# A change to a kernel

A Trainium2 kernel in raw Bass. Each change is traced through the code before it is run; then its result is given, and at the end why.

## The inputs

From the reference program:

~~~python
D_MODEL = 1024
BATCH = 1
SEQ = 512
DEPTH = 2
H_A = 8
D_A = 64
H_I = 4
D_I = 64
TOPK_MAX = 256
H_B = 4
D_B = 64
D_FF = 2816
CONV_W = 3
PLE_DIM = 256
ROPE_THETA = 10000.0
Q_BLOCK = 128
EPS = 1e-6
W_A = H_A * D_A
W_B = H_B * 2 * D_B
N_IN = W_A + D_A + D_A + H_I * D_I + D_I + H_I + 2 * (H_B * 2 * D_B) + W_B + 2 * D_MODEL
DEPTH_2 = 1
CHUNK = 64
N_PREV_CHUNKS = 8
BAND = (N_PREV_CHUNKS + 1) * CHUNK
HEAD_DIM = 64
N_HEADS_ATTN = 8
N_HEADS_RWKV = 8
D_ATTN = N_HEADS_ATTN * HEAD_DIM
D_RWKV = N_HEADS_RWKV * HEAD_DIM
REL_CLIP = 128
DECAY_LORA = 64
AAA_LORA = 64
MV_LORA = 32
GATE_LORA = 160
N_GROUPS = 4
EXPERTS_PER_GROUP = 8
N_EXPERTS = N_GROUPS * EXPERTS_PER_GROUP
TOP_K_IN_GROUP = 2
D_EXPERT = 256
D_PLE = 256
DEEPNORM_ALPHA = (2 * DEPTH_2) ** 0.25
DEEPNORM_BETA = (8 * DEPTH_2) ** -0.25
LN_EPS = 1e-5
GN_EPS = 64e-5
NEG_INF = -1e30
Q0 = 0
K0 = D_ATTN
V0 = 2 * D_ATTN
RW0 = 3 * D_ATTN
RW_COLS = 3 * D_RWKV + DECAY_LORA + AAA_LORA + GATE_LORA
def setup_inputs(seed=0):
    out = dict(first_inputs(seed))
    for name, value in second_inputs(seed + 1).items():
        if name != "x":
            out[name + "_2"] = value
    return out
def setup_inputs(seed=0):
    import zlib
    import numpy as np
    out = dict(_drawn_inputs(seed))
    spreads = {}
    factors = {'g_qa': 5.098,
     'g_ka': 5.593,
     'lam_q1': 2.971,
     'lam_k2': 2.721,
     'g_ple_norm': 3.547,
     'rel_bias_2': 44.139,
     'decay_up_2': 6.228,
     'aaa_base_2': 8.0,
     'k_k_2': 200.0,
     'k_a_2': 8.0,
     'r_k_2': 3.493,
     'gn_g_2': 30.923,
     'gn_b_2': 78.153,
     'router_grp_bias_2': 6.672,
     'router_exp_bias_2': 22.042}
    for name, (base, spread) in spreads.items():
        noise = np.random.default_rng([zlib.crc32(name.encode()), seed]).standard_normal(out[name].shape)
        drawn = base * np.exp(spread * noise) if base else spread * noise
        out[name] = __import__('jax').numpy.asarray(drawn.astype(out[name].dtype))
    for name, factor in factors.items():
        out[name] = (out[name] * factor).astype(out[name].dtype)
    return out
~~~

## The kernel

This version passes the check below. Parts that the changes do not touch are left out, as marked.

~~~python
import math
from contextlib import ExitStack
import numpy as np
import concourse.bass as bass
from concourse import mybir
F32 = mybir.dt.float32
F32R = mybir.dt.float32r
ALU = mybir.AluOpType
ACT = mybir.ActivationFunctionType
AX = mybir.AxisListType
T = 512
D = 1024
KT = 8
NEG = -1.0e30
GONE = -3.0e38
EPS = 1e-6
LN_EPS = 1e-5
GN_EPS = 64e-5
ALPHA = 2.0 ** 0.25
BLK = 2048
# ... lines 21 to 26 stand in the diff
    parts = {}
    out = []
    at = 0
    def put(name, a):
        nonlocal at
        a = np.asarray(a, np.float32).reshape(128, -1)
        parts[name] = (at, at + a.shape[1])
        at += a.shape[1]
        out.append(a)
    p = np.arange(128)
    put("ident", np.eye(128))
    put("ones", np.ones((128, 128)))
    put("blk", (p[:, None] // 64) == (p[None, :] // 64))
    swap = (p // 64) * 64 + (p % 64 + 32) % 64
    put("rot", (p[:, None] == swap[None, :]))
    inv = (np.float32(1) / np.power(np.float32(10000), np.arange(0, 64, 2, dtype=np.float32) / np.float32(64))).astype(np.float32)
    ang = (np.arange(T, dtype=np.float32)[:, None] * inv[None, :]).astype(np.float64).T
    cos, sin = np.cos(ang)[p % 32], np.sin(ang)[p % 32]
    put("cos", cos)
    put("sin", np.where((p % 64 < 32)[:, None], -sin, sin))
    x = np.arange(T)
# ... lines 48 to 80 left out
class Queue:
# ... lines 82 to 85 left out
    def w(self, *tickets):
        for t in tickets:
            if t is None:
                continue
            if isinstance(t, list):
                self.w(*t)
                continue
            sem, name, value = t
            if self.seen.get(name, 0) < value:
                self.engine.wait_ge(sem, value)
                self.seen[name] = value
    def inc(self, ins):
        self.count += 1
        ins.then_inc(self.sem, 1)
        return (self.sem, self.name, self.count)
    def last(self):
        return (self.sem, self.name, self.count) if self.count else None
# ... lines 103 to 105 left out
        self.free = []
class Pool:
    def __init__(self, aps):
        self.slots = [Slot(a) for a in aps]
    def get(self):
        assert self.slots, "no slot is free"
        return self.slots.pop(0)
    def put(self, slot, *tickets):
        slot.free = list(tickets)
        self.slots.append(slot)
def program(nc, A, out, sizes, cparts, stop=None, dbg=None):
# ... lines 117 to 119 left out
    with ctx:
# ... lines 121 to 125 left out
        P = Queue(pe, sem("s_pe"), "pe")
        V = Queue(dve, sem("s_dve"), "dve")
        S = Queue(act, sem("s_act"), "act")
        G = Queue(pool, sem("s_pool"), "pool")
        Y = Queue(sync, None, "sync")
        class Dma:
            def __init__(self, name):
                self.sem, self.name, self.n = sem(name), name, 0
            def start(self, queue, dst, src):
                self.n += 16
                queue.engine.dma_start(dst, src).then_inc(self.sem, 16)
                return (self.sem, self.name, self.n)
        hT = sb("hT", [128, KT, T])
        XH = sb("XH", [128, KT, T], F32R)
        XL = sb("XL", [128, KT, T], F32R)
        raw = sb("raw", [128, 2, BLK])
        wh = sb("wh", [128, 3, BLK], F32R)
        wl = sb("wl", [128, 3, BLK], F32R)
        cst = sb("cst", [128, n_const])
        sml = sb("sml", [128, n_small])
        NAR = 15120
        base = (nc.sbuf_base + 31) // 32 * 32
        ar = sb("arena", [128, NAR])
        rounded = nc.alloc_sbuf_tensor_at("arena_rounded", [128, NAR], F32R, offset=base)
# ... lines 150 to 155 stand in the diff
        xtok = nc.dram_tensor("xtok", (T, D), F32, kind="Internal").ap()
        ytok = nc.dram_tensor("ytok", (2 * T, D), F32, kind="Internal").ap()
        scr = sb("scr", [128, 9, T])
        tiny = sb("tiny", [128, 256])
        weight = tiny[:, 0:8]
        def C(name):
            a, b = cparts[name]
            return cst[:, a:b]
        def K(name, j=None):
            a, b = sp[name]
            return sml[:, a:b] if j is None else sml[:, a + j:a + j + 1]
        banks = Pool([ctx.enter_context(nc.psum_tensor(f"bank{i}", [128, T], F32))[:, :] for i in range(8)])
        scratch = Pool([scr[:, i, :] for i in range(9)])
        def everything():
            return [P.last(), V.last(), S.last(), G.last()]
        d_c, d_s, d_x = Dma("d_c"), Dma("d_s"), Dma("d_x")
        t_c = d_c.start(Y, cst[:, :], A["consts"])
        t_s = d_s.start(Y, sml[:, :], A["small"])
        t_x = d_x.start(Y, hT[:, :, :], A["xT"])
        for q in (P, V, S, G):
            q.w(t_c, t_s, t_x)
        d_raw = [Dma(f"d_raw{i}") for i in range(2)]
        class Stream:
# ... lines 179 to 185 left out
            def load(self):
# ... lines 187 to 189 left out
                if n >= 2:
                    Y.w(*self.split_t[n - 2])
                k = sizes[n]
                self.raw_t.append(d_raw[n % 2].start(Y, raw[:, n % 2, 0:k], A["W"][n, :, 0:k]))
# ... lines 194 to 210 left out
            def next(self, n_cols):
                n = self.used
                self.used += 1
                while self.split <= n:
                    self.cut()
                P.w(*self.split_t[n])
                k = sizes[n]
                return [x[:, n % 3, 0:k].rearrange("p (k n) -> p k n", n=n_cols) for x in (wh, wl)]
            def finished(self, ticket):
                self.done[self.used - 1] = ticket
                while self.split < self.used + 2:
                    if self.split >= len(sizes) or (self.split >= 3 and self.split - 3 not in self.done):
                        break
                    self.cut()
        stream = Stream()
        for _ in range(2):
            stream.load()
        bg = []
        def background(n):
            while n and bg:
                if next(bg[0], None) is None:
                    bg.pop(0)
                n -= 1
        later = []
        def settle(n):
            while n and later:
# ... lines 237 to 249 stand in the diff
            n = len(ks)
            for i, (k, xh, xl, *ready) in enumerate(ks):
                P.w(*(ready or [x_ready[k] if ks is xk else None]))
                a, z = first and i == 0, last and i == n - 1
                pe.matmul(ps, h[:, k, c0:c1], xh, start=a, stop=False)
                pe.matmul(ps, h[:, k, c0:c1], xl, start=False, stop=False)
                mm = pe.matmul(ps, l[:, k, c0:c1], xh, start=False, stop=z)
            return P.inc(mm)
        def linear(n_cols, ks, evac, step=3):
            w = stream.next(n_cols)
            got = []
            for i in range((n_cols + 127) // 128):
                m = min(128, n_cols - 128 * i)
                b = banks.get()
                P.w(*b.free)
                t = products(b.ap[0:m, :], w, None, ks, 128 * i, 128 * i + m, True, True)
                got.append((b, t))
            stream.finished(t)
            for i, (b, t) in enumerate(got):
                evac(i, b, t)
            settle(3)
            background(step)
        def natural(n_cols, evac):
            h, l = stream.next(n_cols)
            got = []
            for ti in range(4):
                b = banks.get()
                P.w(*b.free)
                tt = slice(128 * ti, 128 * ti + 128)
                for k in range(KT):
                    P.w(x_ready[k])
                    pe.matmul(b.ap[:, 0:n_cols], XH[:, k, tt], h[:, k, :], start=k == 0, stop=False)
                    pe.matmul(b.ap[:, 0:n_cols], XL[:, k, tt], h[:, k, :], start=False, stop=False)
                    mm = pe.matmul(b.ap[:, 0:n_cols], XH[:, k, tt], l[:, k, :], start=False, stop=k == KT - 1)
                got.append((b, P.inc(mm)))
            stream.finished(got[-1][1])
# ... lines 286 to 289 left out
        xk = [(k, XH[:, k, :], XL[:, k, :]) for k in range(KT)]
        x_ready = [None] * KT
        def tz(a, b=None):
            return tiny[:, a:a + 1] if b is None else tiny[:, a:b]
        cols = [0]
        def tiny4():
            cols[0] = (cols[0] + 1) % 16
            return 160 + 4 * cols[0]
        class Running:
            def __init__(self, square=True):
                self.square, self.acc, self.t = square, None, None
            def add(self, src, *ready):
                if self.acc is None:
# ... lines 303 to 362 left out
        def rms(gain, run):
# ... lines 364 to 371 left out
            for k in range(KT + 1):
                if k < KT:
# ... lines 374 to 380 left out
                if k:
                    u, tu_, th = us[k - 1]
                    V.w(tu_, th)
                    x_ready[k - 1] = V.inc(dve.tensor_tensor(XL[:, k - 1, :], u.ap, XH[:, k - 1, :].bitcast(F32),
                                                             ALU.subtract))
                    scratch.put(u, x_ready[k - 1], th)
            banks.put(b, tu)
            return fence
        def layer_norm(g, b_, j, run, split=True):
# ... lines 390 to 401 left out
            for k in range(KT):
# ... lines 403 to 407 left out
                for ti in range(4):
                    mm = pe.matmul(b2.ap[:, ti:ti + 1], s.ap[:, 128 * ti:128 * ti + 128], C("ones")[:, 0:1],
                                   start=k == 0 and ti == 0, stop=k == KT - 1,
# ... lines 411 to 418 left out
            for k in range(KT + 1):
                if k < KT:
# ... lines 421 to 431 left out
                if k:
                    u, tn_, th = us[k - 1]
                    if split:
                        V.w(tn_, th)
                        x_ready[k - 1] = V.inc(dve.tensor_tensor(XL[:, k - 1, :], hT[:, k - 1, :],
# ... lines 437 to 440 left out
        def rope(dst, t_dst, scale=None):
# ... lines 442 to 453 left out
            if scale is not None:
                sb_, ts = scale
                V.w(ts, t3)
# ... lines 457 to 459 left out
        class HeadNorm:
# ... lines 461 to 465 left out
            def add(self, dst, gain, b, t):
# ... lines 467 to 469 left out
                ts = S.inc(act.activation(s.ap, b.ap, ACT.Square))
                V.w(ts)
                td = V.inc(dve.tensor_scalar(dst, b.ap, K(gain, 0), None, ALU.mult))
                banks.put(b, ts, td)
                P.w(ts)
                a, _ = cparts["hsel"]
# ... lines 476 to 479 left out
            def close(self, put):
# ... lines 481 to 490 left out
                a, _ = cparts["hbr"]
# ... lines 492 to 549 left out
            t = P.inc(mm)
            scratch.put(o, t)
            yield True
            if finish:
                yield from finish(acc[0], t)
        def A_(off, n):
            return ar[:, off:off + n]
        def A3(off, k, n=T):
            return ar[:, off:off + k * n].rearrange("p (k n) -> p k n", n=n)
        def evac_add(n0, run=None):
            def f(i, b, t):
                V.w(t)
                t = V.inc(dve.tensor_tensor(hT[:, n0 + i, :], b.ap, hT[:, n0 + i, :], ALU.add))
                banks.put(b, t)
                if run:
                    run.add(hT[:, n0 + i, :], t)
            return f
        def dump(src, *tickets):
            d = Dma("d_dump")
# ... lines 569 to 590 stand in the diff
                for i in range(2):
                    for which, X in ((0, XA), (1, XB)):
                        b = banks.get()
                        P.w(*b.free)
                        t = products(b.ap, w, None, [(4 * which + k, X[0][:, k, :], X[1][:, k, :]) for k in range(4)],
                                     128 * i, 128 * i + 128, True, True)
                        done.append((i, which, b, t))
                stream.finished(t)
                for i, which, b, t in done:
                    s, ts = sg[which, i]
                    o = mixf[:, 2 * j + i, :]
                    V.w(t, ts)
                    if which == 0:
                        t0 = V.inc(dve.tensor_tensor(o, b.ap, s.ap, ALU.mult))
                        banks.put(b, t0)
                        scratch.put(s, t0)
                    else:
                        t1 = V.inc(dve.tensor_tensor(s.ap, b.ap, s.ap, ALU.mult))
                        banks.put(b, t1)
# ... lines 610 to 615 left out
            for k in range(KT):
                x_ready[k] = split_x(XH[:, k, :], XL[:, k, :], mixf[:, k, :], t2)
        def first_layer(li, run, run_out):
# ... lines 619 to 646 left out
                def f(b, t):
                    V.w(t)
                    td = V.inc(dve.tensor_copy(dst, b.ap))
                    banks.put(b, td)
                    def turn():
                        ready[name] = rope(dst, td)
                        yield True
                    later.append(turn())
                return f
            hk = HeadNorm(1)
            linear(256, xk, lambda i, b, t: keep(A_(KI, 512), "ki")(b, t) if i == 0 else keep(A_(QI, 512), "qi0")(b, t))
            linear(256, xk, lambda i, b, t: keep(A_(QI + 512, 512), "qi1")(b, t) if i == 0
# ... lines 659 to 712 left out
            for j in range(2):
                linear(256, xk, lambda i, b, t, j=j: hn.add(A_(QA + 512 * (2 * j + i), 512), f"gqa{li}", b, t), 8)
# ... lines 715 to 717 left out
            for j in range(2):
                linear(256, xk, lambda i, b, t, j=j: hn.add(A_(QB + 512 * (2 * j + i), 512), f"gqb{li}", b, t), 8)
            later.append(hn.close(tqb.__setitem__))
            hn = HeadNorm(4)
            for j in range(2):
                linear(256, xk, lambda i, b, t, j=j: hn.add(A_(KB + 512 * (2 * j + i), 512), f"gkb{li}", b, t), 8)
# ... lines 724 to 727 left out
                def f(ti, b, t):
                    V.w(t)
                    td = V.inc(dve.tensor_copy(vb[:, ti, c0:c0 + 256], b.ap[:, 0:256]))
                    banks.put(b, td)
                    tvb.append(td)
# ... lines 733 to 735 left out
            obh = arr_r[:, 0:2048].rearrange("p (k n) -> p k n", n=T)
            obl = arr_r[:, OBL:OBL + 2048].rearrange("p (k n) -> p k n", n=T)
# ... lines 738 to 742 left out
            last = {}
            def diff_head(ti, h, acc):
# ... lines 745 to 753 left out
                while two:
                    two = [g for g in two if next(g, None) is not None]
                    last["qk"] = P.last()
# ... lines 757 to 782 left out
                ts = S.inc(act.activation(s.ap, acc.ap, ACT.Copy))
                tq = S.inc(act.activation(q.ap, acc.ap, ACT.Square))
                banks.put(acc, tq)
                yield True
                b, t = total(q, tq)
                yield True
                r, t = inverse_root(b, t, 1.0 / 128, EPS)
                V.w(t, ts)
                t = V.inc(dve.scalar_tensor_tensor(out=s.ap, in0=s.ap, scalar=K(f"gsub{li}", 0), in1=r.ap,
                                                   op0=ALU.mult, op1=ALU.mult))
                scratch.put(r, t)
                V.w(t)
                t = V.inc(dve.tensor_scalar(s.ap, s.ap, 1.0 - lam_init, None, ALU.mult))
                yield True
                s3 = s.ap.rearrange("p (h n) -> p h n", h=4)
                tt = slice(128 * ti, 128 * ti + 128)
                last["ob"] = split_x(obh[:, :, tt], obl[:, :, tt], s3, t)
                scratch.put(s, last["ob"])
            jobs = []
# ... lines 802 to 808 stand in the diff
            S.w(last["qk"])
            V.w(last["qk"])
            P.w(ready["wv", 3])
            def keep_oa(ti):
                def f(acc, t):
                    a3 = acc.ap.rearrange("p (h n) -> p h n", h=4)
                    tt = slice(128 * ti, 128 * ti + 128)
                    last["oa"] = split_x(oah[:, :, tt], oal[:, :, tt], a3, t)
                    banks.put(acc, last["oa"])
                    yield True
                return f
            def out_of(h):
                r0 = 64 * (h % 2)
                return lambda b: b.ap[r0:r0 + 64, 128 * (h // 2):128 * (h // 2) + 128]
            jobs = []
            for ti in range(4):
                n = 128 * (ti + 1)
                mask = C("causal")[:, 512 - n:512] if ti == 0 else mb[:, ti, 0:n]
                acc = []
                for h in range(8):
                    r0 = 64 * (h % 2)
                    jobs.append(attend(A_(QA + 512 * (h // 2), 512)[r0:r0 + 64, 128 * ti:128 * ti + 128],
# ... lines 831 to 837 stand in the diff
            for j in range(4):
                linear(256, xk, evac_add(2 * j, run))
            if stop == f"mix{li}":
                return
            rms(f"gffn{li}", run)
            run = Running()
            f0 = 0
            for c in FCH:
                uh = arr_r[:, 0:4096].rearrange("p (k n) -> p k n", n=T)
                ul = arr_r[:, 4096:8192].rearrange("p (k n) -> p k n", n=T)
                fence = [P.last()]
                S.w(*fence)
                V.w(*fence)
                ready_u = {}
                for j in range(0, c, 2):
                    conv = {}
                    def evac_conv(which, j=j):
                        def f(i, b, t):
                            fi = f0 + j + i + 22 * which
                            s = scratch.get()
                            S.w(t, *s.free)
                            t0 = S.inc(act.activation(s.ap, b.ap, ACT.Identity, scale=K(f"cw2{li}", fi),
                                                      bias=K(f"cb{li}", fi)))
                            V.w(t0, t)
                            t1 = V.inc(dve.scalar_tensor_tensor(out=s.ap[:, 1:T], in0=b.ap[:, 0:T - 1],
                                                                scalar=K(f"cw1{li}", fi), in1=s.ap[:, 1:T],
                                                                op0=ALU.mult, op1=ALU.add))
                            V.w(t1)
                            t2 = V.inc(dve.scalar_tensor_tensor(out=s.ap[:, 2:T], in0=b.ap[:, 0:T - 2],
                                                                scalar=K(f"cw0{li}", fi), in1=s.ap[:, 2:T],
                                                                op0=ALU.mult, op1=ALU.add))
                            banks.put(b, t0, t2)
                            if which == 0:
                                S.w(t2)
                                t2 = S.inc(act.activation(s.ap, s.ap, ACT.Gelu_apprx_tanh))
                                conv[i] = (s, t2)
                            else:
                                g, tg = conv[i]
                                V.w(t2, tg)
                                t3 = V.inc(dve.tensor_tensor(s.ap, s.ap, g.ap, ALU.mult))
                                scratch.put(g, t3)
                                t4 = split_x(uh[:, j + i, :], ul[:, j + i, :], s.ap, t3)
                                scratch.put(s, t4)
                                ready_u[j + i] = t4
                        return f
                    linear(256, xk, evac_conv(0))
                    linear(256, xk, evac_conv(1))
                ku = [(k, uh[:, k, :], ul[:, k, :], ready_u[k]) for k in range(c)]
                for j in range(4):
                    linear(256, ku, evac_add(2 * j, run if c == FCH[-1] and f0 + c == 22 else None))
# ... lines 888 to 890 left out
            Y.w(*rms(f"gple{li}", run))
            pt = A3(0, 2)
            ph = arr_r[:, 1024:2048].rearrange("p (k n) -> p k n", n=T)
            pl = arr_r[:, 2048:3072].rearrange("p (k n) -> p k n", n=T)
            pp = A3(4096, 8)
            t = d_p.start(Y, pt, A["pT"][li])
# ... lines 897 to 900 left out
            for j in range(4):
                def f(i, b, t, j=j):
                    s = scratch.get()
                    S.w(t, *s.free)
                    ts = S.inc(act.activation(s.ap, b.ap, ACT.Sigmoid))
                    banks.put(b, ts)
                    V.w(ts)
                    t1 = V.inc(dve.tensor_tensor(s.ap, s.ap, pp[:, 2 * j + i, :], ALU.mult))
                    V.w(t1)
                    t1 = V.inc(dve.tensor_tensor(hT[:, 2 * j + i, :], hT[:, 2 * j + i, :], s.ap, ALU.add))
                    scratch.put(s, t1)
                    run_out.add(hT[:, 2 * j + i, :], t1)
                linear(256, xk, f)
        def embed(ph, pl, pp):
            w = stream.next(1024)
            for i in range(8):
# ... lines 917 to 920 left out
                if i == 7:
                    stream.finished(t)
# ... lines 923 to 927 left out
        d_p = Dma("d_p")
        run = Running()
        for k in range(KT):
# ... lines 931 to 945 left out
        for q in (V, S, P, Y):
# ... lines 947 to 949 left out
        d_b = Dma("d_b")
        t_b = d_b.start(Y, ar[:, BI:BI + 4096], A["bias"])
# ... lines 952 to 956 left out
        Y.w(*fence)
        t_hs = d_sp.start(Y, hsave, hT[:, :, :])
        rdy = {}
        def evac_to(dst, name):
            def f(i, b, t):
                S.w(t)
                rdy[name, i] = S.inc(act.activation(dst(i), b.ap, ACT.Copy))
                banks.put(b, rdy[name, i])
            return f
        for name, off in (("q", QO), ("k", KO)):
            for j in range(2):
                linear(256, xk, evac_to(lambda i, off=off, j=j: A_(off + 512 * (2 * j + i), 512), (name, j)))
        vn = A3(VO, 4)
        def evac_vn(c0):
            def f(ti, b, t):
                S.w(t)
                rdy["v"] = S.inc(act.activation(vn[:, ti, c0:c0 + 256], b.ap[:, 0:256], ACT.Copy))
                banks.put(b, rdy["v"])
# ... lines 975 to 980 left out
        last = {}
        def keep_ya(ti):
            def f(acc, t):
                S.w(t)
                last["ya"] = S.inc(act.activation(ya[:, :, 128 * ti:128 * ti + 128],
                                                  acc.ap.rearrange("p (h n) -> p h n", h=4), ACT.Copy))
                banks.put(acc, last["ya"])
                yield True
# ... lines 989 to 992 left out
        jobs = []
        for ti in range(4):
            n = 128 * (ti + 1)
            acc = []
            for h in range(8):
                r0 = 64 * (h % 2)
                j, i = divmod(h // 2, 2)
                jobs.append(attend(A_(QO + 512 * (h // 2), 512)[r0:r0 + 64, 128 * ti:128 * ti + 128],
# ... lines 1001 to 1004 left out
        units(jobs)
        Y.w(last["ya"])
        t_ys = d_sp2.start(Y, ysave, ya)
# ... lines 1008 to 1016 left out
        def mixed(dst, b, t, col, rows=128):
# ... lines 1018 to 1020 left out
            t1 = V.inc(dve.scalar_tensor_tensor(out=dst[:, 1:T], in0=b.ap[0:rows, 0:T - 1], scalar=K("mu", col)[0:rows, :],
                                                in1=dst[:, 1:T], op0=ALU.mult, op1=ALU.add))
            banks.put(b, t1)
            return t1
        def evac_lo(i, b, t):
# ... lines 1026 to 1029 left out
            else:
                t = mixed(GD[:, 0, :], b, t, 13)
                S.w(t)
                rdy["gd"] = S.inc(act.activation(GD[:, 0, :], GD[:, 0, :], ACT.Sigmoid))
        def evac_g1(i, b, t):
            t = mixed(GD[0:32, 1, :], b, t, 14, 32)
            S.w(t)
            rdy["gd"] = S.inc(act.activation(GD[0:32, 1, :], GD[0:32, 1, :], ACT.Sigmoid))
        linear(256, xk, evac_lo)
        linear(32, xk, evac_g1)
# ... lines 1040 to 1053 left out
        d_l = [Dma(f"d_l{i}") for i in range(2)]
        out_t = []
        def recurrence(j):
# ... lines 1057 to 1063 left out
            YT = Bt
# ... lines 1065 to 1070 left out
            Y.w(*lora.free)
            t_l = d_l[j % 2].start(Y, lora.ap[:, 0:384], A["lora"][j])
# ... lines 1073 to 1076 left out
            linear(256, xk, evac_rk)
            linear(128, xk, lambda i, b, t: rk.__setitem__(2, mixed(vT, b, t, 8 + j)))
            yield True
            def low_rank(r0, r1, dst, base):
# ... lines 1081 to 1085 left out
                t = S.inc(act.activation(dst, b.ap, ACT.Sigmoid, bias=K(base, j)))
# ... lines 1087 to 1113 left out
            ts = S.inc(act.activation(s.ap, kkT, ACT.Square))
            yield True
            b, t = total(s, ts, "blk")
# ... lines 1117 to 1275 left out
            for c in range(8):
# ... lines 1277 to 1325 left out
                for h in range(2):
                    hr = 64 * h
                    d = (slice(hr, hr + 64), slice(hr, hr + 64))
# ... lines 1329 to 1350 left out
            S.w(t, *s.free)
            ts = S.inc(act.activation(s.ap, YT, ACT.Square))
            yield True
            b, t = total(s, ts, "blk")
            yield True
            r, t = inverse_root(b, t, 1.0 / 64, GN_EPS)
            V.w(t)
            t = V.inc(dve.scalar_tensor_tensor(out=YT, in0=YT, scalar=K("gng", j), in1=r.ap, op0=ALU.mult, op1=ALU.mult))
            scratch.put(r, t)
            V.w(t)
            t = V.inc(dve.scalar_tensor_tensor(out=YT, in0=YT, scalar=K("gnb", j), in1=BV, op0=ALU.add, op1=ALU.add))
            b = banks.get()
            P.w(*b.free)
            pe.matmul(b.ap, lora.ap[:, 128:256], GD[:, 0, :], start=True, stop=False)
            tg = P.inc(pe.matmul(b.ap, lora.ap[0:32, 256:384], GD[0:32, 1, :], start=False, stop=True))
            scratch.put(lora, tg)
            yield True
            V.w(tg, t)
            t_yr = V.inc(dve.tensor_tensor(yr[:, j, :], b.ap, YT, ALU.mult))
# ... lines 1370 to 1382 stand in the diff
        t_yb = d_sp2.start(Y, ya, ysave)
        if stop in ("rwkv", "attn2"):
            V.w(t_yr, t_hr, t_yb)
            t = V.inc(dve.memset(hT[:, 0:4, :], 0.0))
            V.w(t)
            V.inc(dve.tensor_copy(hT[:, 0:4, :], ya))
            V.inc(dve.tensor_copy(hT[:, 4:8, :], yr))
            dump(hT[:, :, :])
            return
        fence = everything()
        for q in (V, S):
            q.w(*fence)
        XA = [arr_r[:, o:o + 2048].rearrange("p (k n) -> p k n", n=T) for o in (4096, 6144)]
        XB = [arr_r[:, o:o + 2048].rearrange("p (k n) -> p k n", n=T) for o in (8192, 10240)]
        t1 = split_x(XA[0], XA[1], ya, t_yb)
        V.w(t_hr)
        t2 = split_x(XB[0], XB[1], yr)
        gated_branches(XA, XB, [t1, t2], 0)
        run = Running(False)
        def evac_alpha(n0):
            def f(i, b, t):
                V.w(t)
                t = V.inc(dve.scalar_tensor_tensor(out=hT[:, n0 + i, :], in0=hT[:, n0 + i, :], scalar=ALPHA,
                                                   in1=b.ap, op0=ALU.mult, op1=ALU.add))
                banks.put(b, t)
                run.add(hT[:, n0 + i, :], t)
            return f
        for j in range(4):
            linear(256, xk, evac_alpha(2 * j))
# ... lines 1412 to 1424 left out
        d_m = Dma("d_m")
        Y.w(*fence)
        t_cm = d_m.start(Y, A_(MOEC, A["moec"].shape[1]), A["moec"])
# ... lines 1428 to 1431 left out
        for ti in range(4):
            for k in range(KT):
                mm = pe.matmul(b.ap[:, 36 * ti:36 * ti + 36], hT[:, k, 128 * ti:128 * ti + 128], wrt[:, k, :],
                               start=k == 0, stop=k == KT - 1)
        t = P.inc(mm)
        xn = A3(8192, 4, 1024)
        d_t = Dma("d_t")
        for ti in range(4):
# ... lines 1440 to 1449 left out
            Y.w(t1)
            t_tok = d_t.start(Y, xtok[128 * ti:128 * ti + 128, :], xn[:, ti, :])
# ... lines 1452 to 1456 left out
        banks.put(b, V.last())
# ... lines 1458 to 1469 left out
        S.w(V.last())
# ... lines 1471 to 1490 left out
        S.w(V.last())
# ... lines 1492 to 1499 left out
        before, count_to = cm[:, 0:128], cm[:, 128:256]
# ... lines 1501 to 1511 left out
        P.w(*b.free, *b2.free, V.last())
# ... lines 1513 to 1525 left out
        banks.put(b2, V.last())
        b2 = banks.get()
        P.w(*b2.free, V.last())
# ... lines 1529 to 1531 left out
        banks.put(b, V.last())
        V.w(t2)
        vv(dve.tensor_copy(basis, b2.ap[:, 0:64]))
        banks.put(b2, V.last())
# ... lines 1536 to 1539 left out
        P.w(*b.free, V.last())
# ... lines 1541 to 1543 left out
        banks.put(b, V.last())
        Y.w(V.last())
# ... lines 1546 to 1565 left out
        banks.put(b, V.last())
        vv(dve.tensor_copy(slots[:, 1, :], fidx))
        vv(dve.tensor_scalar(gidx_, fidx, 512.0, -512.0, ALU.is_ge, ALU.mult))
        vv(dve.tensor_tensor(gidx_, gidx_, fidx, ALU.add))
        vv(dve.tensor_copy(slots[:, 0, :], gidx_))
        assert len(scratch.slots) == 9
        fence = everything() + [t_tok]
        for q in (V, S, P, G, Y):
# ... lines 1574 to 1588 left out
        d_e = [Dma(f"d_e{i}") for i in range(4)]
        class Experts:
            def __init__(self):
                self.loaded = self.split = self.used = 0
                self.raw_t, self.split_t, self.done = [], [], []
                for _ in range(4):
                    self.load()
            def load(self):
# ... lines 1597 to 1599 left out
                if n >= 4:
                    Y.w(*self.split_t[2 * (n - 4)], *self.split_t[2 * (n - 4) + 1])
# ... lines 1602 to 1604 left out
                self.raw_t.append(d_e[n % 4].start(Y, A_(2048 * (n % 4), 2048), src))
# ... lines 1606 to 1623 left out
            def next(self, n_cols):
                n = self.used
                self.used += 1
                while self.split <= n:
                    self.cut()
                P.w(*self.split_t[n])
                s_ = n % 4
                return [x[:, 2 * s_:2 * s_ + 2, :].rearrange(flat).rearrange("p (k n) -> p k n", n=n_cols)
                        for x in (XH, XL)]
            def finished(self, ticket):
                self.done.append(ticket)
                while self.split < min(self.used + 3, 2 * len(order)):
                    self.cut()
        experts = Experts()
        d_g = [Dma(f"d_g{i}") for i in range(3)]
        d_y = [Dma(f"d_y{i}") for i in range(2)]
        t_gather, t_scatter, turned_t, xs_t, xs_read = {}, {}, {}, {}, {}
        def gather(i):
# ... lines 1642 to 1646 left out
            pool.indirect_dma_start(xe[i % 3], None, xtok, bass.IndirectOffsetOnAxis(ap=slots[:, 0, i:i + 1], axis=0),
                                    bounds_check=T - 1, oob_is_err=False).then_inc(d.sem, 16)
            t_gather[i] = (d.sem, d.name, d.n)
        def tokens(i):
# ... lines 1651 to 1662 left out
            for half, (b, t) in enumerate(two):
                src = b.ap.rearrange("p (k n) -> p k n", n=128)
                kk = slice(4 * half, 4 * half + 4)
# ... lines 1666 to 1668 left out
        def hidden(i):
            b = banks.get()
            P.w(*b.free, xs_t[i])
            xh, xl = xs[i % 2]
            for q in range(4):
                h, l = experts.next(512)
                for kk in range(2):
                    k = 2 * q + kk
                    pe.matmul(b.ap, xh[:, k, :], h[:, kk, :], start=k == 0, stop=False)
                    pe.matmul(b.ap, xl[:, k, :], h[:, kk, :], start=False, stop=False)
                    mm = pe.matmul(b.ap, xh[:, k, :], l[:, kk, :], start=False, stop=k == 7)
                t = P.inc(mm)
                experts.finished(t)
# ... lines 1682 to 1684 left out
            ts = S.inc(act.activation(s, b.ap[:, 0:256], ACT.Silu))
            V.w(ts)
# ... lines 1687 to 1698 left out
        def down(i):
            two = [banks.get(), banks.get()]
            P.w(*two[0].free, *two[1].free, hid_t["x"])
            for kt in range(2):
                h, l = experts.next(512)
# ... lines 1704 to 1709 left out
                experts.finished(t)
# ... lines 1711 to 1720 left out
            pool.indirect_dma_start(ytok, bass.IndirectOffsetOnAxis(ap=slots[:, 1, i:i + 1], axis=0), y_, None,
                                    bounds_check=2 * T - 1, oob_is_err=False).then_inc(d.sem, 16)
# ... lines 1723 to 1734 left out
        for q in (V, S, P, G, Y):
            q.w(*fence)
        y2 = [A3(4096 * c_, 4, 1024) for c_ in range(2)]
        d_r = [Dma(f"d_r{i}") for i in range(4)]
        got = []
        for ti in range(4):
            for c_ in range(2):
                r0 = T * c_ + 128 * ti
                t = d_r[ti].start(Y, y2[c_][:, ti, :], ytok[r0:r0 + 128, :])
            got.append(t)
        run = Running(False)
        eight = [banks.get() for _ in range(8)]
        for b in eight:
            P.w(*b.free)
        for ti in range(4):
# ... lines 1750 to 1755 left out
            for k in range(KT):
# ... lines 1757 to 1769 left out
        for q in (V, S, Y):
            q.w(*fence)
        pt = A3(0, 2)
        ph = arr_r[:, 1024:2048].rearrange("p (k n) -> p k n", n=T)
        pl = arr_r[:, 2048:3072].rearrange("p (k n) -> p k n", n=T)
        pp = A3(4096, 8)
        t = d_p.start(Y, pt, A["pT"][2])
# ... lines 1777 to 1781 left out
        for j in range(4):
            def f_e(i, b, t, j=j):
                s = scratch.get()
                S.w(t, *s.free)
                ts = S.inc(act.activation(s.ap, b.ap, ACT.Sigmoid))
                banks.put(b, ts)
                V.w(ts)
# ... lines 1789 to 1794 left out
            linear(256, xk, f_e)
        t = layer_norm("lng", "lnb", 16, run, split=False)
        Y.w(t)
        d_o = Dma("d_o")
        Y.w(d_o.start(Y, out, hT[:, :, :]))
def weight_blocks(W):
    blocks = []
    def cols(w, idx, k0=0, k1=None):
        w = w[128 * k0:(128 * k1 if k1 else None)]
        k = w.shape[0] // 128
        return w.reshape(k, 128, w.shape[1])[:, :, idx].transpose(1, 0, 2).reshape(128, -1)
    r = np.arange
    for i in range(2):
        w = W["w_in"][i]
        ka, ki = r(512, 576), r(896, 960)
        qa, qi, qb, kb, vb = r(0, 512), r(640, 896), r(964, 1476), r(1476, 1988), r(1988, 2500)
        blocks.append(cols(w, np.concatenate([ki, ki, qi[:128]])))
        blocks.append(cols(w, np.concatenate([qi[128:], ka, ka])))
        blocks.append(cols(w, np.concatenate([r(576, 640), r(960, 964)])))
        for c in (qa, qb, kb, vb):
            blocks += [cols(w, c[:256]), cols(w, c[256:])]
# ... lines 1816 to 1821 stand in the diff
        f0 = 0
        for c in FCH:
            for j in range(0, c, 2):
                s = r(128 * (f0 + j), 128 * (f0 + j) + 256)
                blocks += [cols(W["w_up"][i], s), cols(W["w_up"][i], 2816 + s)]
            for j in range(4):
                blocks.append(cols(W["w_down"][i], r(256 * j, 256 * j + 256), f0, f0 + c))
            f0 += c
        blocks.append(cols(W["w_ple_proj"][i], r(1024)))
        for j in range(4):
            blocks.append(cols(W["w_ple_gate"][i], r(256 * j, 256 * j + 256)))
    w = W["w_in_2"][0]
    for c in (r(0, 512), r(512, 1024), r(1024, 1536)):
        blocks += [cols(w, c[:256]), cols(w, c[256:])]
    RW = 1536
    blocks.append(cols(w, r(RW + 1536, RW + 1792)))
    blocks.append(cols(w, r(RW + 1792, RW + 1824)))
# ... lines 1839 to 1847 stand in the diff
    blocks.append(cols(W["ple_proj_2"][0], r(1024)))
    for j in range(4):
        blocks.append(cols(W["ple_gate_2"][0], r(256 * j, 256 * j + 256)))
    return blocks
def expert_weights(W):
    gu = np.concatenate([W["exp_gate_2"][0], W["exp_up_2"][0]], axis=2)
    gu = gu.reshape(32, 2, 4, 128, 512).transpose(0, 1, 3, 2, 4).reshape(32, 2, 128, BLK)
    dn = W["exp_down_2"][0].reshape(32, 2, 128, 1024).transpose(0, 2, 1, 3).reshape(32, 1, 128, BLK)
    return np.ascontiguousarray(np.concatenate([gu, dn], axis=1))
def slot_consts():
    p = np.arange(128)[:, None]
    x = np.arange(8)[None, :]
    upto = np.zeros((128, 64))
    e = np.arange(32)
    upto[0:32, 0:32] = e[:, None] < e[None, :]
    upto[0:32, 32:64] = e[:, None] <= e[None, :]
    parts = [p < np.arange(128)[None, :], np.arange(128)[None, :] + 0 * p, np.arange(NT)[None, :] + 0 * p,
             128 * x + p - 4096, upto, p]
    return np.concatenate([np.asarray(a, np.float32) for a in parts], axis=1)
def columns(v):
    return np.asarray(v).reshape(-1, 128).T
def lay_out(inp):
    W = {k: np.asarray(v) for k, v in inp.items()}
# ... lines 1871 to 1873 left out
    def put(name, a):
        x, y = parts[name]
        small[:, x:y] = a
    def twice(v):
        return np.concatenate([v, v])[:, None]
    for i in range(2):
# ... lines 1880 to 1883 left out
        a, _ = parts[f"lam{i}"]
# ... lines 1885 to 1893 left out
    a, _ = parts["mu"]
# ... lines 1895 to 1907 left out
    for j in range(4):
        c = slice(128 * j, 128 * j + 128)
# ... lines 1910 to 1916 left out
    tiles = {
# ... lines 1918 to 1921 left out
        "xT": np.ascontiguousarray(W["x"][0].T.reshape(8, 128, 512).transpose(1, 0, 2)),
        "pT": np.ascontiguousarray(p_all.transpose(0, 2, 1).reshape(3, 2, 128, 512).transpose(0, 2, 1, 3)),
    }
    blocks = weight_blocks(W)
    sizes = [b.shape[1] for b in blocks]
    big = np.zeros((len(blocks), 128, BLK), np.float32)
    for i, b in enumerate(blocks):
# ... lines 1929 to 1933 left out
def kernel(**inputs):
# ... lines 1935 to 1939 left out
    for name, a in tiles.items():
        arrays[f"in_{name}"] = a
        args[name] = nc.dram_tensor(f"in_{name}", a.shape, mybir.dt.from_np(a.dtype), kind="ExternalInput").ap()
    out = nc.dram_tensor("out_y", (128, 8, 512), F32, kind="ExternalOutput").ap()
# ... lines 1944 to 1946 left out
    return y.transpose(1, 0, 2).reshape(1024, 512).T.reshape(1, 512, 1024)
~~~

## The check

Each version is built for the chip and then run in the instruction-level simulator with its race detector on. The run must end, and the outputs must be finite and agree with the reference within bounds. A version can fail by a data race, a semaphore race, a deadlock, NaN or inf, wrong values, a read of memory that it has not written, or a refusal by the build. The simulator fills memory that was never written with NaN and refuses most reads of bytes that still belong to an earlier tile.

## Change 1, to the kernel above

~~~diff
--- before.py
+++ after.py
@@ -21,6 +21,7 @@
 FCH = [8, 8, 6]
 NT = 39
 LAG = 55
+GATE_STEPS = (1, 2)
 MOEC = 13624
 POOL_CUTS = (2, 5)
 def const_table():
@@ -150,6 +151,7 @@
         arr_r = rounded[:, :]
         slots = sb("slots", [128, 2, NT], mybir.dt.int32)
         owner = sb("owner", [1, 128], mybir.dt.int32)
+        gsave = nc.dram_tensor("gsave", (4, 2, 2, 128, T), F32, kind="Internal").ap()
         hsave = nc.dram_tensor("hsave", (128, KT, T), F32, kind="Internal").ap()
         ysave = nc.dram_tensor("ysave", (128, 4, T), F32, kind="Internal").ap()
         d_sp, d_sp2 = Dma("d_sp"), Dma("d_sp2")
@@ -237,13 +239,21 @@
                 if next(later[0], None) is None:
                     later.pop(0)
                 n -= 1
-        def units(jobs, every=1, fill=0):
+        def units(jobs, every=1, fill=0, beside=None, n=0):
             jobs, live, r = list(jobs), [], 0
             while jobs or live:
                 if jobs and r % every == 0:
                     live.append(jobs.pop(0))
                 r += 1
-                live = [g for g in live if next(g, None) is not None]
+                still, due = [], 0.0
+                for g in live:
+                    if next(g, None) is not None:
+                        still.append(g)
+                    due += n / len(live)
+                    while due >= 1 and beside:
+                        next(beside, None)
+                        due -= 1
+                live = still
                 background(fill)
         def products(ps, w, x, ks, c0, c1, first, last):
             h, l = w
@@ -569,22 +579,59 @@
             Y.w(*everything())
             t = d.start(Y, out, src)
             Y.w(t)
+        d_gw = [Dma(f"d_gw{i}") for i in range(4)]
+        d_gr = [Dma(f"d_gr{i}") for i in range(8)]
+        n_gate = [0]
+        gate_t = [None] * 4
+        def gates(js):
+            for j in js:
+                for which in range(2):
+                    h, l = stream.next(256)
+                    for i in range(2):
+                        while len(banks.slots) < 2:
+                            yield True
+                        b = banks.get()
+                        P.w(*b.free)
+                        c = slice(128 * i, 128 * i + 128)
+                        for k, xh, xl in xk:
+                            P.w(x_ready[k])
+                            pe.matmul(b.ap, h[:, k, c], xh, start=k == 0, stop=False)
+                            pe.matmul(b.ap, h[:, k, c], xl, start=False, stop=False)
+                            mm = pe.matmul(b.ap, l[:, k, c], xh, start=False, stop=k == KT - 1)
+                            if k % 2 and k < KT - 1:
+                                yield True
+                        t = P.inc(mm)
+                        if i:
+                            stream.finished(t)
+                        while len(scratch.slots) < 2:
+                            yield True
+                        s = scratch.get()
+                        S.w(t, *s.free)
+                        ts = S.inc(act.activation(s.ap, b.ap, ACT.Sigmoid))
+                        banks.put(b, ts)
+                        n = n_gate[0] % 4
+                        n_gate[0] += 1
+                        Y.w(ts, gate_t[n])
+                        gate_t[n] = d_gw[n].start(Y, gsave[j, which, i], s.ap)
+                        scratch.put(s, gate_t[n])
+                        yield True
         def gated_branches(XA, XB, t_in, c0):
             mixf = A3(c0, 8)
             fence = everything()
             V.w(*fence)
+            Y.w(*gate_t)
+            ahead = {}
+            def fetch(j):
+                for which in range(2):
+                    for i in range(2):
+                        s = scratch.get()
+                        Y.w(*s.free)
+                        ahead[j, which, i] = (s, d_gr[4 * (j % 2) + 2 * which + i].start(Y, s.ap, gsave[j, which, i]))
+            fetch(0)
             for j in range(4):
-                sg = {}
-                def gate(which):
-                    def f(i, b, t):
-                        s = scratch.get()
-                        S.w(t, *s.free)
-                        ts = S.inc(act.activation(s.ap, b.ap, ACT.Sigmoid))
-                        banks.put(b, ts)
-                        sg[which, i] = (s, ts)
-                    return f
-                linear(256, xk, gate(0))
-                linear(256, xk, gate(1))
+                if j < 3:
+                    fetch(j + 1)
+                sg = {(which, i): ahead[j, which, i] for which in range(2) for i in range(2)}
                 w = stream.next(256)
                 P.w(*t_in)
                 done = []
@@ -802,7 +849,8 @@
             for ti in range(4):
                 acc = []
                 jobs += [diff_head(ti, h, acc) for h in range(4)]
-            units(jobs, every=2, fill=4)
+            beside = gates(range(4))
+            units(jobs, every=2, fill=4, beside=beside, n=GATE_STEPS[0])
             background(1000)
             oah = arr_r[:, QB:QB + 2048].rearrange("p (k n) -> p k n", n=T)
             oal = arr_r[:, KB:KB + 2048].rearrange("p (k n) -> p k n", n=T)
@@ -831,7 +879,9 @@
                                        A_(KA, 512)[r0:r0 + 64, 0:n], lambda j: wv[:, j, 0:64], mask, ti,
                                        [tqa[h // 2], ready["ka"], t_mask[ti]], acc, out_of(h), h == 0,
                                        keep_oa(ti) if h == 7 else None))
-            units(jobs)
+            units(jobs, beside=beside, n=GATE_STEPS[1])
+            for _ in beside:
+                pass
             t_oa, t_ob = last["oa"], last["ob"]
             gated_branches((oah, oal), (obh, obl), [t_oa, t_ob], 4096)
             run = Running()
@@ -1370,13 +1420,25 @@
             banks.put(b, t_yr)
             freed[j % 2] = everything()
             out_t.append(t_yr)
-        waiting, live, since = [recurrence(j) for j in range(4)], [], 0
+        waiting, live, since, beside = [recurrence(j) for j in range(4)], [], 0, iter(())
         while waiting or live:
             if waiting and len(live) < 2 and (not live or since >= LAG):
+                for _ in beside:
+                    pass
                 live.append(waiting.pop(0))
+                next(live[-1])
+                beside = gates([3 - len(waiting)])
                 since = 0
             since += 1
-            live = [g for g in live if next(g, None) is not None]
+            still = []
+            for g in live:
+                if next(g, None) is not None:
+                    still.append(g)
+                if since % 2:
+                    next(beside, None)
+            live = still
+        for _ in beside:
+            pass
         t_yr = out_t
         Y.w(*everything())
         t_hr = d_sp.start(Y, hT[:, :, :], hsave)
@@ -1816,6 +1878,8 @@
         for j in range(4):
             s = r(256 * j, 256 * j + 256)
             blocks += [cols(w, 2500 + s), cols(w, 3524 + s)]
+        for j in range(4):
+            s = r(256 * j, 256 * j + 256)
             blocks.append(np.concatenate([cols(W["w_branch_a"][i], s), cols(W["w_branch_b"][i], s)], axis=1))
         for j in range(4):
             blocks.append(cols(W["w_out"][i], r(256 * j, 256 * j + 256)))
@@ -1839,9 +1903,10 @@
     for j in range(4):
         s = r(RW + 128 * j, RW + 128 * j + 128)
         blocks += [cols(w, np.concatenate([s, 512 + s])), cols(w, 1024 + s)]
+        s = r(256 * j, 256 * j + 256)
+        blocks += [cols(w, 3360 + s), cols(w, 4384 + s)]
     for j in range(4):
         s = r(256 * j, 256 * j + 256)
-        blocks += [cols(w, 3360 + s), cols(w, 4384 + s)]
         blocks.append(np.concatenate([cols(W["w_branch_attn_2"][0], s), cols(W["w_branch_rwkv_2"][0], s)], axis=1))
     for j in range(4):
         blocks.append(cols(W["w_out_2"][0], r(256 * j, 256 * j + 256)))
~~~

### Trace

1. The diff, in order.
 - `GATE_STEPS = (1, 2)`: two pacing counts.
 - `gsave`: a DRAM tensor (4, 2, 2, 128, T).
 - `units`: gains `beside` and `n`, and advances a side generator between jobs.
 - `d_gw` (4 semaphores), `d_gr` (8), `gate_t`, and `gates`: gate matmuls, sigmoid and a store to `gsave`.
 - `gated_branches`: the gate matmuls are replaced by `fetch`, which loads gates from `gsave` into scratch slots.
 - First layer: both `units` calls take `beside`, and the remainder is drained.
 - Recurrence loop: `gates([j])` runs beside each recurrence.
 - `weight_blocks`: gate blocks move ahead of branch blocks in both places.

2. Weight order. In the first layer `gates(range(4))` takes blocks a0, b0, a1, b1 … a3, b3, then four branch blocks follow, then `w_out`. The new list has eight gate blocks, then four branch blocks, then `w_out`. Neither `units` section prints another `stream.next`, and `for _ in beside: pass` drains before `gated_branches`. In the second layer, each j gives rk, v, gate a, gate b. `next(live[-1])` runs the two `linear` calls before their printed `yield True`, then `gates([3 - len(waiting)])` gives j = 0 when three remain. The previous `beside` is drained before the next recurrence starts. The orders match.

3. Does `finished` credit the wrong block, since it uses `self.used - 1`? Within `gates`, `next` and `finished` bracket one block, and nothing else calls `next` between them. The credit is right.

4. PSUM. A gate accumulates 24 matmuls in its own bank, with `start=k == 0` only on the first. The Trainium skill (PSUM) says a first matmul clears bits only in its own 2 KiB bank, and each pool entry is a separate bank-sized tensor. Interleaved heads use other banks, so no accumulation is disturbed. The bank is freed with `ts`, after S has read it.

5. Can the pools run dry or spin? `gates` waits while `len(banks.slots) < 2` and likewise for scratch, leaving one entry after its get. With one live recurrence, 55 rounds give about 28 steps on odd rounds against 16 ordinary yields, so the drain has normally nothing left. The peak holdings of `attend` stand in lines left out, so an assertion there cannot be settled from the page.

6. Gate stores. `Y.w(ts, gate_t[n])` waits for the sigmoid and the earlier store on the same semaphore before `d_gw[n]` starts again. So each `d_gw` semaphore has at most one DMA in flight. The scratch slot is freed with the store's ticket, so a next writer waits. `Y.w(*gate_t)` before `fetch(0)` covers all sixteen stores: each last ticket follows a wait on its predecessors. `gsave` is written before it is read, over each whole [128, T] piece.

7. Operands. The sigmoid reads PSUM on S and writes SBUF; DMA moves only SBUF and DRAM; the multiplies take one PSUM input and one SBUF input. All are legal. In `gated_branches` the peak is 4 slots for j plus 4 for j + 1, that is 8 of 9.

8. Fetch semaphores: `d_gr[4 * (j % 2) + 2 * which + i]`. Pieces of j = 0 use indices 0..3 with value 16, j = 1 uses 4..7 with value 16, j = 2 uses 0..3 again with value 32. Does anything order the j = 2 start after V's wait of 16? `fetch` has only `Y.w(*s.free)`. Unlike `gates`, it does not name the earlier ticket of that semaphore. The slots have to be followed.

9. Slots by hand, with nine in the pool, s0..s8. `fetch(0)` takes s0 (w0,i0), s1 (w0,i1), s2 (w1,i0), s3 (w1,i1). `fetch(1)` takes s4..s7. The pool holds s8. `done` is filled with i outermost, so V consumes and frees at j = 0 in the order (w0,i0) s0, (w1,i0) s2, (w0,i1) s1, (w1,i1) s3. The exact put for `which == 1` is in lines left out; the first put `scratch.put(s, t0)` is printed. Next, `fetch(2)` at the top of j = 1 asks in the order (w0,i0), (w0,i1), (w1,i0), (w1,i1).
 - (w0,i0), `d_gr[0]`, gets s8, whose `free` predates `fetch(0)`. No order with V's wait `d_gr[0] >= 16`.
 - (w0,i1), `d_gr[1]`, gets s0, freed by V's first multiply. V waits on `d_gr[1] >= 16` only at its third piece. No order either.

10. Might the pool hold only eight, making s8 absent? Then (w0,i0) gets s0 and is ordered by `t0`, but (w0,i1) gets s2, whose ticket belongs to the second piece, while the wait for `d_gr[1]` belongs to the third. That ticket does not follow the wait for `d_gr[1]`.

11. Might Y be ordered by weight loads instead? In j = 0, `stream.next` and `stream.finished` run before `V.w(t, ts)` in the text, so any split ticket that Y awaits in `load` comes from work issued ahead of V's gate waits. `fetch(2)` precedes the `stream.next` of j = 1. The `seen` values on Y for V thus stop before the waits in question. `fence = everything()` is awaited by V, not Y, and is older still.

12. Does the common Y queue order the two DMAs? The Trainium skill (DMA: Bandwidth & Descriptors) says completion is not FIFO per issuing engine, and that with two DMAs in flight on one semaphore a wait can pass before the first has fully landed. So V's `d_gr[0] >= 16` at j = 0 can be met by increments of the j = 2 load mixed with those of the j = 0 load. The j = 1 and j = 3 pair on indices 4..7 has a similar shape: `fetch(3)` starts before j = 1's work finishes in order with Y, its slots coming from j = 1 in mismatched order.

13. Other data hazards in the moved reads. `XH` and `XL` stay unchanged until `split_x` at the end of `gated_branches`, after V's fence and all products. `mixf` is written after the same fence. Neither fails.

14. Forecast. Weight order, stores and PSUM hold. Bank peaks cannot be fully seen. The reuse of `d_gr` between j and j + 2, guarded only by slot tickets that belong to other pieces, leaves a wait that two loads' increments can meet. It follows from the program order on every schedule, so a race over semaphores is expected first. The remaining doubt is whether the detector treats loads of one queue as ordered.

Verdict before the run: it fails with a semaphore race (chance of passing: 33 in 100).

### Result

The version failed with a semaphore race.

~~~text
SemaphoreRace: SP (I-3484) increments semaphore 115:d_gr0 from 16 to 32 and is not ordered after DVE (I-3467)'s wait for it >= 16, which can be met by SP (I-3393) (incremented it to 16) and also by this update: on hardware the wait may pass after either.
~~~

## Trying a fix

Steps 8 and 9 found this fault: I-3467 is DVE's wait for `d_gr0` at 16, and I-3484 the reload that takes it to 32 while that slot's tickets predate the wait. SP needs a DVE ticket issued after all four waits; `V.last()` in `fetch` covers every index and call.

~~~diff
--- before.py
+++ after.py
@@ -623,4 +623,5 @@
             ahead = {}
             def fetch(j):
+                Y.w(V.last())
                 for which in range(2):
                     for i in range(2):
~~~

At `fetch(2)` and `fetch(3)` the newest DVE ticket follows every multiply of the earlier j with the same indices, so each reload is ordered after the wait it could have met. A later call is covered likewise. Y waits only for work already emitted, so no cycle arises, and slot counts stay as they were. The remaining risk is a second fault, hidden so far, in the left-out users of the banks or scratch slots. Chance of passing: 86 in 100.

The patched version passed the check.

The run confirms the repair in the simulator; the patched version was not run on a chip. `Y.w(V.last())` orders the reloads of all eight `d_gr` semaphores after DVE's waits, and so removes the fault from each of them that had it. It orders more than needed: the Y queue waits for all DVE work emitted so far, where the earlier load's own ticket would do. `d_gw` needs no mending, as `Y.w(ts, gate_t[n])` already orders its stores.

## Why change 1 failed

An increment that a wait did not count is safe when it is ordered after that wait, or after the increments that the wait counted; the new load had neither order. Before the change the gates never left the chip's buffers: DVE waited on `S.inc` tickets, which one engine raises in program order, and no gate was loaded by DMA.

A chip could be harmed: the Trainium skill (DMA: Bandwidth & Descriptors) says that with two DMAs in flight on one semaphore, the later one's early engine completions can fill the count, and DVE would read gates not yet landed. Not run on a chip; it needs both loads in flight.

The trace in hindsight. The forecast was right. Steps 8 and 9 decided it. Step 12 errs in a detail: by step 9's count the first slot of `fetch(3)` is s3, freed at j = 0 and not at j = 1, and `d_gr[6]` gets s6, whose ticket does follow DVE's wait on it. Step 14 is too wide where it says that only tickets of other pieces guard the reuse: by the same count `d_gr[2]` gets s2 and `d_gr[6]` gets s6, each with the ticket of its own piece. Step 8's values are those of the first call of `gated_branches`; later calls count on from there.

Steps 2, 3, 5, 9 and 11 rest partly on left-out lines: the start of `recurrence`, what else may call `next` during the yields, `attend`, the second `scratch.put`, part of `load`, and `cut`. The result settles step 14's doubt: the checker does not take two SP loads on one semaphore as ordered for the wait.

By the same slot count, `d_gr[1]`, `d_gr[3]` and, of indices 4 to 7, all but 6 lacked the order too; the message does not name them, and the patched version orders them with the same wait. Step 5's doubt over the assertion is settled as well: `Pool.get` asserts while the program is built, and the failing version was built and reached the simulator.

To carry over. When prefetch loads reuse a semaphore by index modulo, check that the issuing queue is ordered after the consumer's wait on that same semaphore, or after the earlier load's completion; a ticket on the recycled buffer need not supply either when slots rotate in a different order.
